# A change to a kernel

A Trainium2 kernel in raw Bass. Each change is traced through the code before it is run; then its result is given, and at the end why.

## The inputs

From the reference program:

~~~python
D_MODEL = 1024
BATCH = 1
SEQ = 512
DEPTH = 1
HEAD_DIM = D_MODEL // 16
RET_HEADS = 8
NSA_HEADS = 8
NSA_KV_GROUPS = 2
HEADS_PER_GROUP = NSA_HEADS // NSA_KV_GROUPS
RET_WIDTH = RET_HEADS * HEAD_DIM
NSA_WIDTH = NSA_HEADS * HEAD_DIM
MIX_WIDTH = RET_WIDTH + NSA_WIDTH
KV_WIDTH = NSA_KV_GROUPS * HEAD_DIM
RET_CHUNK = 128
RET_ROPE_BASE = 10000.0
NSA_ROPE_BASE = 500000.0
ROPE_DIM = HEAD_DIM // 4
CMP_BLOCK = 32
CMP_STRIDE = 16
CMP_HIDDEN = 256
SLC_BLOCK = 64
SLC_TOPK = 16
WINDOW = 512
NSA_QBLK = 64
NEG = -1e30
BIG = 1e9
EPS = 1e-6
SPLITS = (RET_WIDTH, RET_WIDTH, RET_WIDTH, RET_WIDTH, NSA_WIDTH, 6 * KV_WIDTH, 3 * NSA_HEADS, NSA_WIDTH)
PROJ_WIDTH = sum(SPLITS)
CHUNK = 64
HEAD_DIM_2 = 64
H_SB = 8
H_CH = 8
W_SB = H_SB * HEAD_DIM_2
W_CH = H_CH * HEAD_DIM_2
MIX_WIDTH_2 = W_SB + W_CH
LOOKBACK = 8
BAND = (LOOKBACK + 1) * CHUNK
REL_CLIP = 128
Q_BLOCK = 128
D_FF = 2816
PLE_DIM = 256
NEG_INF = -1e30
_drawn_inputs = setup_inputs
def setup_inputs(seed=0):
    out = dict(first_inputs(seed))
    for name, value in second_inputs(seed + 1).items():
        if name != "x":
            out[name + "_2"] = value
    return out
def setup_inputs(seed=0):
    import zlib
    import numpy as np
    out = dict(_drawn_inputs(seed))
    spreads = {}
    factors = {'g_post': 2.729,
     'cmp_pe_k': 8.0,
     'cmp_w1_k': 2.773,
     'cmp_w2_k': 2.838,
     'cmp_pe_v': 4.865,
     'rel_bias_2': 8.0,
     'g_ffn2_pre_2': 2.855,
     'g_ffn2_post_2': 4.161}
    for name, (base, spread) in spreads.items():
        noise = np.random.default_rng([zlib.crc32(name.encode()), seed]).standard_normal(out[name].shape)
        drawn = base * np.exp(spread * noise) if base else spread * noise
        out[name] = __import__('jax').numpy.asarray(drawn.astype(out[name].dtype))
    for name, factor in factors.items():
        out[name] = (out[name] * factor).astype(out[name].dtype)
    return out
~~~

## The kernel

This version passes the check below. Parts that the changes do not touch are left out, as marked.

~~~python
from contextlib import ExitStack
import numpy as np
import concourse.bass as bass
from concourse import mybir
P = 128
SEQ = 512
DM = 1024
KT = DM // P
TT = SEQ // P
HD = 64
NH = 8
FF = 2816
# ... lines 13 to 37 left out
HALF = SEQ // 2
# ... lines 39 to 47 left out
def build(nc, a):
    with ExitStack() as ctx:
# ... lines 50 to 52 left out
        OFF_X = base
# ... lines 54 to 61 left out
        X = at("X", OFF_X, [P, KT, SEQ])
# ... lines 63 to 123 left out
        T = [at(f"T{n}", OFF_T + n * 2 * KB, [P, SEQ]) for n in range(12)]
# ... lines 125 to 140 left out
        CONST = small("CONST", [P, 5, P])
        IDENT, SWAP, ONES, CENTER, HEAD_ONES = (CONST[:, n, :] for n in range(5))
# ... lines 143 to 165 left out
        B = [nc.alloc_psum_tensor(f"B{n}", [P, SEQ], F32) for n in range(6)]
# ... lines 167 to 187 left out
            def mark(self, ins):
                self.n += 1
                ins.then_inc(self.sem, 1)
                return ins
        def wait(eng, s, value):
            if value > 0:
                eng.wait_ge(*((s.sem, s.base + value) if isinstance(s, Event) else (s, value)))
# ... lines 195 to 229 left out
        E = {n: Event(n) for n in (
            "silu_c converted ada_dot gain_cols x_sq angle sines x_stats u_t u_hi u_lo "
            "y_copy y_sq y_sum y_st y_ln y_rstd y_t x_new nu_hi nu_lo n_sq n_sum n_st n_ln n_rstd half "
# ... lines 233 to 236 left out
            "sb_z sb_m sb_l sb_sp sb_spm sb_sph sb_spl sb_zz sb_p sb_pm sb_hi sb_lo sb_pv "
            "p5_q p5_hi p5_lo p5_vhi p5_vlo rt_tr rt "
            "pt_hi pt_lo pp ep pl_s".split())}
        E["x_rstd"] = Event("", E["silu_c"], 1)
        pl_y, at_x, at_m, at_hi, at_lo = (Event(n) for n in "pl_y at_x at_m at_hi at_lo".split())
        f_g, f_s, f_u, f_h, f_hh, f_hl = (sem(n) for n in "f_g f_s f_u f_h f_hh f_hl".split())
        NSA = {n: Event("nsa_" + n) for n in "s max exp rec sc tr hi lo pv".split()}
        BAND = {n: Event("", NSA[n], 64) for n in "s max exp rec sc tr hi lo pv".split()}
        SBN = {n: Event("sbn_" + n) for n in "y sq sum st ln std m hi lo".split()}
        BDN = {n: Event("", SBN[n], {"y": 8, "st": 2, "sum": 2, "ln": 1, "std": 1}.get(n, 4)) for n in "y sq sum st ln std m hi lo".split()}
        R_RING = [T[0], T[1], T[8], T[9]]
        S_RING = [T[0], T[1], T[6], T[7], T[8], T[9], W_S[0], W_S[1]]
        T_RING = [T[10], T[11], T[0], T[1]]
        R_BANK = [B[3], B[4], B[5], B[6]]
        GN_BANK = [B[2], B[2], B[2], B[6]]
        cmp_mask = Event("", E["cmp_dup"], 2)
        S_BANK, PT_BANK = [B[2], B[3], B[4], B[5]], [B[6], B[7]]
        SP_RING, P_RING = ([T[n] for n in ring] for ring in ((2, 3, 8, 9), (4, 5, 10, 11)))
        Q_RING = [T[8], T[9], T[6], T[7]]
        ROT_AT = [d for d in range(32) if P1_KIND[d] == ROT]
        P1_ROT = {d: r for r, d in enumerate(ROT_AT)}
        ROT_DONE = {d + (4 if d < 12 else 1): r for d, r in P1_ROT.items()}
        ROT_HI = ([(QRH[:, j, :], 1.0) for j in range(4)] + [(KRH[:, j, :], 1.0) for j in range(4)]
                  + [(QNH[:, j, :], SCALE) for j in range(4)] + [(KNH[:, j, :], 1.0) for j in range(2)])
        ROT_LO = ([QRL[:, j, :] for j in range(4)] + [KRL[:, j, :] for j in range(4)]
                  + [QNL[:, j, :] for j in range(4)] + [KNL[:, j, :] for j in range(2)])
        P5_KIND = ([None] * 8 + [TOK] * 4) * 2
        P5_HI = [W[:, j, :] for W in (QAH, KAH, QBH, KBH) for j in range(4)]
        P5_LO = [W[:, j, :] for W in (QAL, KAL, QBL, KBL) for j in range(4)]
# ... lines 266 to 271 stand in the diff
        for phase, d0 in (("p2", D_P2), ("d1", D_D1 + 16), ("p6", D_P6), ("d2", D_D2 + 16), ("pg", D_PG)):
            for m in range(8):
                PHASE_OF[d0 + m] = (phase, m)
        P5_PAIRS = (((3, 2), (0, 1), D_P5 + 8, (VAH, VAL)), ((1, 0), (6, 7), D_P5 + 8, (VAH, VAL)),
                    ((0, 1), (6, 7), D_P5 + 20, (VBH, VBL)), ((2, 3), (6, 7), D_P5 + 20, (VBH, VBL)))
        VALUE_STEPS = {0: [(0, k) for k in range(6)] + [(1, k) for k in range(6)] + [(0, 6), (0, 7), (1, 6), (1, 7)],
                       1: [(0, 0), (0, 1), (1, 0), (1, 1), (0, 2), (0, 3), (1, 2), (1, 3), (0, 4), (0, 5), (0, 6), (0, 7)]
                          + [(1, k) for k in range(4, 8)],
                       2: [(0, k) for k in range(6)] + [(1, k) for k in range(4)] + [(0, 6), (0, 7)] + [(1, k) for k in range(4, 8)]}
        VALUE_STEPS[3] = VALUE_STEPS[1]
        P5_STEPS = ([("v", pair, s, k) for pair in (0, 1) for s, k in VALUE_STEPS[pair]]
                    + [("f", i, 0, k) for i in range(8) for k in range(KT)]
                    + [("v", pair, s, k) for pair in (2, 3) for s, k in VALUE_STEPS[pair]])
        def first_step(n):
            return min(6 + 4 * min(n, 16) + 3 * max(0, min(n - 16, 16)) + 4 * max(0, n - 32), len(P5_STEPS))
        ROUND_OF = {step: n for n in range(36) for step in range(first_step(n) if n else 0, first_step(n + 1))}
        P5_ENDS = [(ROUND_OF[e] + 1, kind, i, s) for e, (kind, i, s, k) in enumerate(P5_STEPS) if k == KT - 1]
        P5_EVICT = {n: 8 + i for n, kind, i, s in P5_ENDS if kind == "f"}
        V_TILES = [(n, P5_PAIRS[i][0][s], P5_PAIRS[i][1][s], P5_PAIRS[i][3], i % 2 == 1 and s == 1)
                   for n, kind, i, s in P5_ENDS if kind == "v"]
        P5_SPLIT = {5: 12, 6: 13, 8: 14, 9: 15, 11: 16, 13: 17, 15: 18, 16: 19, 19: 20, 21: 21, 24: 22, 26: 23}
        vb_done = Event("", E["rt_tr"], 1)
        SQ_SLOT, SQ_SUMS, SQ_LEFT = {SBN["y"]: (0, 1, 0, 0), BDN["y"]: (0, 1, 2, 3)}, {SBN["y"]: ((1, 0), (1, 0)), BDN["y"]: ((1, 0), (2, 1))}, {SBN["y"]: (1, 0), BDN["y"]: (2, 3)}
        x_kept = nc.dram_tensor("x_kept", (DM, SEQ), F32).ap()
        def x_halves(x):
            return [(X[:, 4 * k:4 * k + 4, :], x[4 * k * P:(4 * k + 4) * P].rearrange("(k p) n -> p k n", p=P)) for k in range(2)]
        def sb_bank(n):
            return B[2 + n % 4]
        def sb_unit(u):
# ... lines 301 to 331 left out
        def _(sp):
# ... lines 333 to 350 left out
            for k in range(2):
                sp.dma_start(X[:, 4 * k:4 * k + 4, :],
# ... lines 353 to 366 left out
            for t in (8, 9):
                for k in range(KT):
                    wait(sp, E["x_new"], 8 * t + k + 1)
                    sp.dma_start(a["out"][k * P:(k + 1) * P, cols_of(t)], X[:, k, cols_of(t)]).then_inc(out_done, 16)
            sp.wait_ge(out_done, 16 * 2 * KT)
        @block.gpsimd
        def _(pool):
# ... lines 374 to 378 left out
            wait(pool, E["u_t"], KT)
            fetch(DECAY[:, :, :], a["decay"], decay_here)
            def scale_weights(units, tag, between=lambda n: None):
                for n, x in enumerate(units):
                    between(n)
                    wait(pool, tag["rec"], n + 1)
                    w, rec = S_RING[n % 8][:, 0:x["L"]], RECS[:, n % 8:n % 8 + 1]
                    if x["gate"] is None:
                        ins = nc.gpsimd.tensor_scalar(w, w, rec, CONST[:, 2, 0:1], ALU.mult, ALU.mult)
                    else:
                        ins = nc.gpsimd.tensor_scalar(w, w, rec, x["gate"], ALU.mult, ALU.mult)
                    tag["sc"].mark(ins)
            pool.wait_ge(mm, D_P2)
            for kv in range(2):
                fetch(W1[:, kv, :, :], a["w1"][kv], (w1_here, w1_rest)[kv])
            wait(pool, E["ret_p"], 32)
            fetch(W2K[:, :, :, :], a["w2k"], w2_here)
            fetch(W2V[:, :, :], a["w2v"], w2_here)
            scale_weights(NSA_UNITS, NSA)
            wait(pool, E["gn_g"], 4)
            wait(pool, at_m, 4)
            for k in range(2):
                fetch(X[:, 4 * k:4 * k + 4, :], a["x"][4 * k * P:(4 * k + 4) * P].rearrange("(k p) n -> p k n", p=P), x_again)
            def sum_y(t, k):
                h = cols_of(t)
                wait(pool, E["y_sq"], 8 * t + k + 1)
                if k >= 2:
                    wait(pool, E["y_sum"], 6 * t + k - 1)
# ... lines 407 to 418 stand in the diff
                        sum_y(t + 1, k)
                    else:
                        sum_n(t, k)
            SHORT = [("y", 1), ("y", 2), ("n", 1), ("y", 3), ("n", 2), ("y", 4), ("n", 3), ("n", 4), ("y", 5),
                     ("y", 6), ("n", 5), ("n", 6)]
            for k in range(1, 7):
                sum_y(0, k)
            sums(0, SHORT)
            for k in range(1, 7):
                sum_n(1, k)
            for k in range(1, 7):
                sum_y(2, k)
            sums(2, SHORT)
            for k in range(1, 7):
                sum_n(3, k)
            def drop_later(tile, done):
                done.mark(nc.gpsimd.affine_select(out=tile[:, 0:P], in_=tile[:, 0:P], pattern=[[1, P]],
                                                  compare_op=ALU.is_gt, fill=0.0, base=0, channel_multiplier=-1))
            def sb_later(u):
                wait(pool, E["sb_sp"], u + 1)
                drop_later(SP_RING[u % 4], E["sb_spm"])
                h, kj = sb_unit(u)
                wait(pool, E["sb_spm"], u + 1)
                wait(pool, E["sb_zz"], 8 * (u // 8 - (kj == 3)))
                E["sb_sph"].mark(nc.gpsimd.tensor_copy(sb_soft_tiles(h, kj)[0], SP_RING[u % 4][:, 0:sb_len(u)]))
            def sb_later_weights(u):
                wait(pool, E["sb_p"], u + 1)
                drop_later(P_RING[u % 4], E["sb_pm"])
            def sum_squares(tag, k):
# ... lines 448 to 450 left out
                tag["sum"].mark(nc.gpsimd.tensor_tensor(SQA[:, to, :], SQA[:, more, :], SQA[:, to, :], ALU.add))
            wait(pool, E["nu_lo"], 32)
# ... lines 453 to 494 left out
        def _(act):
            chain = Chain(act, "act_chain")
            def f(out, in_, func, **kw):
                return nc.scalar.activation(out, in_, func, **kw)
# ... lines 499 to 502 left out
            def hi_of_weights(d):
                act.wait_ge(raw_here[d % SLOTS], 16 * (d // SLOTS + 1))
                if d in PHASE_OF:
                    phase, m = PHASE_OF[d]
                    hi = kept_weights(phase, m)[0]
                    if phase in ("d1", "d2"):
                        act.wait_ge(mm, d - m - (8 if m < 5 else 0))
                    f(hi[:, :], RAW[:, d % SLOTS, 0:hi.shape[1]], ACT.Copy).then_inc(w_hi, 1)
                else:
                    f(WH[:, d % SLOTS, :], RAW[:, d % SLOTS, :], ACT.Copy).then_inc(w_hi, 1)
            def y_square(t, m, src):
                if m >= 2:
                    wait(act, E["y_sum"], 6 * t + max(1, m - 2))
                E["y_sq"].mark(f(T[8 + m % 2][:, cols_of(t)], src, ACT.Square))
            def y_out(t, n, bank, Y, m=None):
                m = n if m is None else m
                y_square(t, n, bank[:, cols_of(t)])
                E["y_copy"].mark(f(Y[:, m, cols_of(t)], bank[:, cols_of(t)], ACT.Copy))
            def y_rms(t):
                wait(act, E["y_st"], 2 * t + 2)
                E["y_ln"].mark(f(T[7][:, cols_of(t)], B[4][:, cols_of(t)], ACT.Ln, scale=1.0 / DM, bias=EPS))
                wait(act, E["y_ln"], t + 1)
                E["y_rstd"].mark(f(T[7][:, cols_of(t)], T[7][:, cols_of(t)], ACT.Exp, scale=-0.5))
            def n_rms(t):
                wait(act, E["n_st"], 2 * t + 2)
                E["n_ln"].mark(f(T[6][:, cols_of(t)], B[5][:, cols_of(t)], ACT.Ln, scale=1.0 / DM, bias=EPS))
                wait(act, E["n_ln"], t + 1)
                E["n_rstd"].mark(f(T[6][:, cols_of(t)], T[6][:, cols_of(t)], ACT.Exp, scale=-0.5))
            def next_hi(t, k, scale):
                h = cols_of(t)
                wait(act, E["x_new"], 8 * t + k + 1)
                if scale is None:
# ... lines 535 to 544 stand in the diff
            def rms(bank, tile):
                wait(act, E["x_stats"], KT + 2)
                E["x_rstd"].mark(f(tile[:, :], bank[:, :], ACT.Ln, scale=1.0 / DM, bias=EPS))
                wait(act, E["x_rstd"], 1)
                E["x_rstd"].mark(f(tile[:, :], tile[:, :], ACT.Exp, scale=-0.5))
            for dst, src, here in ((VECS[:, :], a["vecs"], vecs_here),
                                   (ONES, a["const"][:, 2, :], vecs_here),
                                   (COLS[:, :], a["cols"], pos_here),
                                   (POSI[:, :], a["positions"].partition_broadcast(P), pos_here)):
                act.dma_start(dst, src).then_inc(here, 16)
            act.wait_ge(c_here, 16)
            E["silu_c"].mark(f(CROW[0:1, :], CROW[0:1, :], ACT.Silu))
            table_set(EXP_LN_SET)
            for k in range(KT):
                act.wait_ge(x_here if k < 4 else x_rest, 16)
                squares(X[:, k, :], k)
            rms(B[5], T[6])
            hi_of_weights(0)
            def u_high(k):
                wait(act, E["u_t"], k + 1)
                E["u_hi"].mark(f(UH[:, k, :], X[:, k, :], ACT.Identity, bias=MOD[:, k:k + 1]))
            for k in range(KT):
                u_high(k)
                if k < 7:
                    hi_of_weights(k + 1)
                if k == 3:
                    for dst, src in ((CONST[:, 0:2, :], a["const"][:, 0:2, :]), (CONST[:, 3:5, :], a["const"][:, 3:5, :]),
                                     (T[0][:, 0:4 * P], a["tri_mask"])):
                        act.dma_start(dst, src).then_inc(const_here, 16)
            wait(act, E["converted"], 2)
            act.wait_ge(tabs_here, 16 * 3)
            for d in range(32):
                if FIRST + 2 <= d + 2 < 32:
                    hi_of_weights(d + 2)
# ... lines 579 to 616 left out
            def gn_sq(p):
                wait(act, E["gn_g"], p + 1)
                wait(act, E["gn_v"], p)
                E["gn_sq"].mark(f(T[11][:, :], GN_BANK[p][:, :], ACT.Square))
# ... lines 621 to 671 left out
            def nsa_ahead(m):
# ... lines 673 to 702 left out
                if m == 37:
                    hi_of_weights(D_P2 + 4)
                    hi_of_weights(D_P2 + 5)
                if m in (29, 31):
                    hi_of_weights(D_P2 + (m - 29) // 2)
                if m == 35:
                    hi_of_weights(D_P2 + 2)
                    hi_of_weights(D_P2 + 3)
            softmax_pairs(NSA_UNITS, NSA, nsa_ahead)
            def project_out(phase, d0, t, scale, up):
                table_set(EXP_LN_SET)
                for m in range(8):
                    if m + 6 < 8:
                        hi_of_weights(d0 + m + 6)
                    wait(act, E["half"], 4 * t + m + 1)
                    y_out(t, m, B[uses[phase, m][0]], Y_H)
                    if phase == "p2" and 3 <= m < 7:
                        hi_of_weights(up + m - 3)
                y_rms(t)
                for m in range(8):
                    act.wait_ge(mm, d0 + m + 1)
                    if phase == "p6" and m == 0:
                        hi_of_weights(up)
                        hi_of_weights(up + 1)
                    elif phase == "p6" and m < 3:
                        hi_of_weights(up + m + 1)
                    y_out(t + 1, m, B[uses[phase, 8 + m][0]], Y_H)
                    for k in ((), (), (0,), (1, 2), (3, 4), (5,), (6,), (7,))[m]:
                        next_hi(t, k, scale)
                y_rms(t + 1)
# ... lines 733 to 745 stand in the diff
                    else:
                        act.wait_ge(f_h, n0 + j // 2 + 1)
                        f(HH[:, j // 2, :], T[5][:, :], ACT.Copy).then_inc(f_hh, 1)
                c4 = d0 // 4
                with act.Fori(1, 11) as i:
                    for j in range(4):
                        nxt = (j + 2) % 4
                        act.wait_ge(raw_here[nxt], i * 16 + 16 * (c4 + 1 + (j >= 2)))
                        f(WH[:, nxt, :], RAW[:, nxt, :], ACT.Copy).then_inc(w_hi, 1)
                        if j % 2 == 0:
                            act.wait_ge(f_g, i * 2 + (n0 + j // 2 + 1))
                            f(T[2 + j // 2][:, :], T[j // 2][:, :], ACT.Silu).then_inc(f_s, 1)
                        else:
                            act.wait_ge(f_h, i * 2 + (n0 + j // 2 + 1))
                            f(HH[:, i * 2 + j // 2, :], T[5][:, :], ACT.Copy).then_inc(f_hh, 1)
            def mlp_down(d0, t, scale):
                table_set(EXP_LN_SET)
                for c in range(16):
                    hi_of_weights(d0 + c + 2)
                    if scale is None and c == 8:
                        act.wait_ge(ple_here, 16)
                        E["pt_hi"].mark(f(PTH[:, :, :], PLT[:, :, :], ACT.Copy))
                for m in range(8):
                    if m + 2 < 8:
                        hi_of_weights(d0 + 16 + m + 2)
                    wait(act, E["half"], 4 * t + m + 1)
                    y_out(t, m, B[DOWN_BANK[m]], Y_U)
                hi_of_weights(d0 + 24)
                hi_of_weights(d0 + 25)
                for n, m in enumerate(SECOND_HALF):
                    act.wait_ge(mm, d0 + 16 + n + 1)
                    y_out(t + 1, n, B[DOWN_BANK[m]], Y_U, m)
                    if scale is not None and n < 2:
                        hi_of_weights(d0 + 26 + n)
                    if n == 0:
                        y_rms(t)
                    for k in ((), (), (0,), (1, 2), (3,), (4,), (5,), (6, 7))[n]:
                        next_hi(t, k, scale)
                    if scale is None and n in (2, 4):
                        hi_of_weights(D_PG + n // 2 - 1)
            project_out("p2", D_P2, 0, VECS[:, V_F1PRE:V_F1PRE + 8], D_F1)
            mlp_up(D_F1, 0, 1, VECS[:, V_F1PRE:V_F1PRE + 8])
            mlp_down(D_D1, 2, VECS[:, V_MPRE:V_MPRE + 8])
# ... lines 789 to 796 stand in the diff
                wait(act, E["sb_m"], u + 1)
                chain.done(f(z, z, ACT.Exp))
                E["sb_l"].mark(f(z, z, ACT.Ln, bias=1.0))
            def sb_weights(u):
                L = sb_len(u)
                wait(act, E["sb_zz"], u + 1)
                wait(act, E["sb_lo"], u - 3)
                E["sb_p"].mark(f(P_RING[u % 4][:, 0:L], sb_bank(u)[:, 0:L], ACT.Exp))
            def sb_weights_hi(u):
                L = sb_len(u)
                wait(act, E["sb_pm"], u + 1)
                wait(act, E["sb_pv"], u - 3)
                E["sb_hi"].mark(f(AHS[:, u % 4, 0:L], P_RING[u % 4][:, 0:L], ACT.Copy))
            for c in range(8):
                if c >= 2:
                    hi_of_weights(D_P5 + c + 2)
                if c == 7:
                    hi_of_weights(D_P5 + 10)
                wait(act, E["p5_q"], c + 1)
                E["p5_hi"].mark(f(P5_HI[c], T[c % 2][:, :], ACT.Copy))
            hi_of_weights(D_P5 + 11)
            def head_out(tag, h, Y, done, count):
                p = h // 2
                wait(act, done, count)
                tag["y"].mark(f(Y[pair_rows(h), p, :], B[h % 2][0:HD, :], ACT.Copy))
                if h % 2 == 1:
                    wait(act, tag["y"], h + 1)
                    if tag is SBN:
                        wait(act, tag["sum"], p - 1)
                    tag["sq"].mark(f(SQA[:, SQ_SLOT[tag["y"]][p], :], Y[:, p, :], ACT.Square))
# ... lines 827 to 834 left out
            def stick_breaking(n):
# ... lines 836 to 853 left out
                if n in P5_SPLIT:
                    hi_of_weights(D_P5 + P5_SPLIT[n])
# ... lines 856 to 859 left out
            def band_ahead(m):
# ... lines 861 to 870 left out
                if m == 16:
                    hi_of_weights(D_P6)
                if m == 19:
                    hi_of_weights(D_P6 + 1)
                    hi_of_weights(D_P6 + 2)
            softmax_pairs(BAND_UNITS, BAND, band_ahead)
            for m in range(3, 6):
                hi_of_weights(D_P6 + m)
# ... lines 879 to 884 left out
            for m in range(KT + 2):
# ... lines 886 to 895 left out
                if m in (6, 9):
                    hi_of_weights(D_PG + m // 3)
            for n in range(17):
                if n >= 1:
                    u = n - 1
                    wait(act, pl_y, n)
                    y_square(8 + u // 8, u % 8, YE[:, u % 8, cols_of(8 + u // 8)])
                if n < 16:
                    m, t = n % 8, 8 + n // 8
                    if n < 8:
                        wait(act, E["half"], 32 + n + 1)
# ... lines 907 to 909 left out
                    E["pl_s"].mark(f(T[m % 2][:, cols_of(t)], B[uses["pg", n][0]][:, cols_of(t)], ACT.Sigmoid))
                    if n < 4:
                        hi_of_weights(D_PG + 4 + n)
# ... lines 913 to 918 left out
        def _(dve):
# ... lines 920 to 922 left out
            def lo_of_weights(d):
                dve.wait_ge(w_hi, d + 1)
                if d in PHASE_OF:
                    hi, lo = kept_weights(*PHASE_OF[d])
                    tt(lo[:, :], RAW[:, d % SLOTS, 0:hi.shape[1]], hi[:, :], ALU.subtract).then_inc(w_lo, 1)
                else:
                    tt(WL[:, d % SLOTS, :], RAW[:, d % SLOTS, :], WH[:, d % SLOTS, :], ALU.subtract).then_inc(w_lo, 1)
            def next_u(t, n, Y, gain, scale, last_stage=False):
                h = cols_of(t)
# ... lines 932 to 934 left out
                if 1 <= n <= KT:
                    k = n - 1
                    wait(dve, E["y_t"], 8 * t + k + 1)
                    E["x_new"].mark(stt(X[:, k, h], T_RING[k % 4][:, h], gain[:, k:k + 1], X[:, k, h], ALU.mult, ALU.add))
                if n >= 2 and not last_stage:
                    k = n - 2
                    wait(dve, E["nu_hi"], 8 * t + k + 1)
                    if scale is None:
                        E["nu_lo"].mark(tt(UL[:, k, h], X[:, k, h], UH[:, k, h], ALU.subtract))
                    else:
                        E["nu_lo"].mark(stt(UL[:, k, h], X[:, k, h], scale[:, k:k + 1], UH[:, k, h], ALU.mult, ALU.subtract))
            E["converted"].mark(v.memset(UH[:, KT - 1, :].bitcast(F32), 0.0))
            def reduced(r, q):
                chain.done(ts(q, r, 1.0 / TWO_PI, ROUND, ALU.mult, ALU.add))
                chain.done(ts(q, q, ROUND, None, ALU.subtract))
                for part in TWO_PI_PARTS:
                    chain.done(stt(r, q, -part, r, ALU.mult, ALU.add))
# ... lines 952 to 955 left out
            def modulation(k):
# ... lines 957 to 960 left out
                chain.done(tt(MOD[:, k:k + KT + 1:KT], DOTS[:, k:k + KT + 1:KT], VECS[:, V_BADA + k:V_BADA + k + KT + 1:KT], ALU.add))
                E["gain_cols"].mark(stt(GS[:, k:k + 1], MOD[:, KT + k:KT + k + 1], 1.0, VECS[:, V_GPRE + k:V_GPRE + k + 1],
                                        ALU.add, ALU.mult))
            def gate_modulation(first, end):
# ... lines 965 to 970 left out
                chain.done(tt(MOD[:, first:end], DOTS[:, first:end], VECS[:, V_BADA + first:V_BADA + end], ALU.add))
            def u_scaled(k):
                wait(dve, E["gain_cols"], k + 1)
                E["u_t"].mark(stt(X[:, k, :], X[:, k, :], GS[:, k:k + 1], T[6][:, :], ALU.mult, ALU.mult))
            def u_low(k):
                wait(dve, E["u_hi"], k + 1)
                E["u_lo"].mark(stt(UL[:, k, :], X[:, k, :], MOD[:, k:k + 1], UH[:, k, :], ALU.add, ALU.subtract))
# ... lines 978 to 989 left out
            lo_of_weights(0)
            u_low(0)
            u_low(1)
            lo_of_weights(1)
            for k in range(2, KT):
                modulation(k)
                u_scaled(k)
                if k < 6:
                    lo_of_weights(k)
                u_low(k)
            v.tensor_copy(CROW[:, :], CROW_P[:, :])
            for d in range(6, 8):
                lo_of_weights(d)
# ... lines 1003 to 1007 left out
            def finish_tables(n):
# ... lines 1009 to 1011 left out
                chain.done(ts(T[2 * n][:, :], T[2 * n][:, :], -2.0, 1.0, ALU.mult, ALU.add))
            for d in range(32):
# ... lines 1014 to 1016 left out
                if r is not None:
# ... lines 1018 to 1023 left out
                    E["q_rot"].mark(tt(T[10][:, :], T[10][:, :], T[11][:, :], ALU.add))
                if FIRST + 2 <= d + 2 < 32:
                    lo_of_weights(d + 2)
# ... lines 1027 to 1038 left out
                if kind == CMP:
# ... lines 1040 to 1042 left out
                    for g in range(2):
                        rows = slice(64 * g, 64 * g + 64)
                        tok = bank[rows, :].rearrange("p (n r) -> p r n", r=16)
                        for l2 in range(2):
                            for part in range(2):
                                pe = PE2[rows, kv, 16 * part + l2:16 * part + 16:2]
                                ins = tt(FC[kv][64 * l2:64 * l2 + 64, 8 * part:8 * part + 8, g, :],
                                         tok[:, l2:16:2, part:part + NC],
                                         pe.unsqueeze(2).broadcast_to([64, 8, NC]), ALU.add)
# ... lines 1052 to 1059 left out
            def compressed_keys_values():
                wait(dve, E["cmp_kv"], 1)
                for g in range(2):
# ... lines 1063 to 1065 left out
                    chain.done(tt(KCF[rows, 0, 0:NC], KCF[rows, 1, 0:NC], KCF[rows, 2, 0:NC], ALU.add))
# ... lines 1067 to 1120 left out
            def compressed_softmax(m):
                if m == 3:
                    for g in range(2):
                        wait(dve, E["cmp_s"], g + 1)
                        cmp_mask.mark(tt(SCB[:, :, 4 * g:4 * g + 4, :], B[g][:, :].rearrange("p (i h k) -> p i h k", i=TT, h=4),
                                              over_heads(0, 4), ALU.add))
                if m == 4:
                    wait(dve, cmp_mask, 2)
                    chain.done(v.tensor_reduce(mx, SCB[:, :, :, :], AX.X, ALU.max))
                if m == 5:
                    E["cmp_sub"].mark(tt(SCB[:, :, :, :], SCB[:, :, :, :], mx.unsqueeze(3).broadcast_to([P, TT, NH, 32]), ALU.subtract))
                if m == 7:
                    wait(dve, E["cmp_exp"], 1)
                    chain.done(v.tensor_reduce(sm, SCB[:, :, :, :], AX.X, ALU.add))
# ... lines 1135 to 1140 left out
            def softmax_pairs(units, tag, ahead):
                N = len(units) // 2
                for m in range(N + 6):
                    ahead(m)
                    if m < N:
                        for s in range(2):
# ... lines 1147 to 1149 left out
                            if units[u]["bias"] is None:
                                ins = v.tensor_reduce(top, S[:, 0:L], AX.X, ALU.max, negate=True)
                            else:
                                wait(dve, tag["tr"], u - 7)
                                dve.wait_ge(*((bias_here, 32) if units[u]["h"] < 2 else (bias_rest, 32 if units[u]["h"] < 4 else 96)))
                                ins = v.tensor_tensor_reduce(S_RING[u % 8][:, 0:L], S[:, 0:L], units[u]["bias"], -1.0, 3.0e38,
                                                             ALU.add, ALU.min, top)
# ... lines 1157 to 1169 left out
            def nsa_ahead(m):
# ... lines 1171 to 1184 left out
                        p = m // 36 + 2 * s
                        wait(dve, at_x, 4 * (m // 36) + 3 + s)
                        at_m.mark(tt(T[10 + s][:, :], T[10 + s][:, :], RG[:, 1, p, :], ALU.mult))
                if m in (21, 37):
                    for s in range(2):
                        p = m // 37 + 2 * s
                        wait(dve, at_hi, 2 * (m // 37) + s + 1)
                        at_lo.mark(tt(UL[:, 4 + p, :], T[10 + s][:, :], UH[:, 4 + p, :], ALU.subtract))
                if m in (30, 32):
                    lo_of_weights(D_P2 + (m - 30) // 2)
                if m in (35, 37):
                    lo_of_weights(D_P2 + 2 + (m - 35) // 2)
            softmax_pairs(NSA_UNITS, NSA, nsa_ahead)
            def project_out(d0, t, gain, scale, up):
                for m in range(6 if t else 4, 8):
                    lo_of_weights(d0 + m)
                if t == 0:
                    for j in range(4):
                        lo_of_weights(up + j)
                dve.wait_ge(x_again, 32 if t == 0 else 64)
                wait(dve, E["y_rstd"], t + 1)
                for n in range(KT + 2):
                    next_u(t, n, Y_H, gain, scale)
                    if t and n >= 6:
                        lo_of_weights(up + n - 6)
                wait(dve, E["y_rstd"], t + 2)
                for n in range(KT + 2):
                    next_u(t + 1, n, Y_H, gain, scale)
# ... lines 1213 to 1226 stand in the diff
                        dve.wait_ge(f_hh, at_n)
                        tt(HL[:, j // 2, :], T[5][:, :], HH[:, j // 2, :], ALU.subtract).then_inc(f_hl, 1)
                        dve.wait_ge(f_hl, at_n)
                with dve.Fori(1, 11) as i:
                    for j in range(4):
                        nxt = (j + 2) % 4
                        dve.wait_ge(w_hi, i * 4 + (d0 + j + 3))
                        tt(WL[:, nxt, :], RAW[:, nxt, :], WH[:, nxt, :], ALU.subtract).then_inc(w_lo, 1)
                        at_n = n0 + j // 2 + 1
                        dve.wait_ge(mm, i * 4 + (d0 + j + 1))
                        if j % 2 == 0:
                            tt(T[j // 2][:, :], B[j][:, :], T[6][:, :], ALU.mult).then_inc(f_g, 1)
                        else:
                            tt(T[4][:, :], B[j][:, :], T[6][:, :], ALU.mult).then_inc(f_u, 1)
                            dve.wait_ge(f_u, i * 2 + at_n)
                            dve.wait_ge(f_s, i * 2 + at_n)
                            tt(T[5][:, :], T[4][:, :], T[2 + j // 2][:, :], ALU.mult).then_inc(f_h, 1)
                            dve.wait_ge(f_hh, i * 2 + at_n)
                            tt(HL[:, i * 2 + j // 2, :], T[5][:, :], HH[:, i * 2 + j // 2, :], ALU.subtract).then_inc(f_hl, 1)
                            dve.wait_ge(f_hl, i * 2 + at_n)
            def mlp_down(d0, t, gain, scale):
                for c in range(22):
                    lo_of_weights(d0 + c + 2)
                    if scale is None and c == 8:
                        wait(dve, E["pt_hi"], 1)
                        E["pt_lo"].mark(tt(PTL[:, :, :], PLT[:, :, :], PTH[:, :, :], ALU.subtract))
                lo_of_weights(d0 + 24)
                lo_of_weights(d0 + 25)
                if scale is not None:
                    lo_of_weights(d0 + 26)
                wait(dve, E["y_rstd"], t + 1)
                for n in range(KT + 2):
                    next_u(t, n, Y_U, gain, scale)
                    if scale is not None and n == KT + 1:
                        lo_of_weights(d0 + 27)
                    if scale is None and n in (4, 6):
                        lo_of_weights(D_PG + n // 2 - 2)
# ... lines 1264 to 1289 left out
            for c in range(8):
                if c >= 2:
                    lo_of_weights(D_P5 + c + 2)
                if c == 7:
                    lo_of_weights(D_P5 + 10)
# ... lines 1295 to 1304 left out
            lo_of_weights(D_P5 + 11)
            def stick_breaking(n):
# ... lines 1307 to 1325 left out
                if n - 1 in P5_SPLIT:
                    lo_of_weights(D_P5 + P5_SPLIT[n - 1])
# ... lines 1328 to 1337 left out
            def band_ahead(m):
# ... lines 1339 to 1345 left out
                if m == 17:
                    lo_of_weights(D_P6)
                if m == 19:
                    lo_of_weights(D_P6 + 1)
                    lo_of_weights(D_P6 + 2)
            softmax_pairs(BAND_UNITS, BAND, band_ahead)
            for m in range(3, 6):
                lo_of_weights(D_P6 + m)
# ... lines 1354 to 1364 left out
            for n in range(KT + 2):
                next_u(7, n, Y_U, SC, None)
                if n in (6, 9):
                    lo_of_weights(D_PG + n // 3)
            PLE_GAIN = VEC2[:, V2_PLE:V2_PLE + 8]
            for n in range(16):
                m, h = n % 8, cols_of(n // 8)
                wait(dve, E["pl_s"], n + 1)
                pl_y.mark(tt(YE[:, m, h], EP[:, m, h], T[m % 2][:, h], ALU.mult))
                if n < 4:
                    lo_of_weights(D_PG + 4 + n)
                if n == 9:
                    wait(dve, E["y_rstd"], 9)
                if 10 <= n < 16:
                    next_u(8, n - 10, YE, PLE_GAIN, None, last_stage=True)
            for n in range(6, KT + 1):
                next_u(8, n, YE, PLE_GAIN, None, last_stage=True)
            wait(dve, E["y_rstd"], 10)
            for n in range(KT + 1):
                next_u(9, n, YE, PLE_GAIN, None, last_stage=True)
        @block.tensor
        def _(pe):
            mat = nc.tensor.matmul
            def stats(k, bank):
                wait(pe, E["x_sq"], k + 1)
                E["x_stats"].mark(mat(bank[:, :], ONES, SQ[:, k % 4, :], start=(k == 0), stop=(k == KT - 1)))
            def y_stats(t):
                h = cols_of(t)
                wait(pe, E["y_sum"], 6 * t + 6)
                if t in (3, 7):
                    wait(pe, E["y_copy"], 8 * t + 8)
                E["y_st"].mark(mat(B[4][:, h], ONES, T[7][:, h], start=True, stop=False))
# ... lines 1397 to 1407 stand in the diff
            def wtile(W, d, n, width=P):
                return W[:, d % SLOTS, n * width:(n + 1) * width]
            def bank_of(phase, n):
                bank, freed = uses[phase, n]
                if freed is not None:
                    wait(pe, *freed)
                return B[bank]
            def feature_chunk(d, out, uh, ul):
                pe.wait_ge(w_lo, d + 1)
                for k in range(KT):
                    ins = mm3(out[:, :], wtile(WH, d, k), wtile(WL, d, k), uh(k), ul(k), k == 0, k == KT - 1)
                ins.then_inc(mm, 1)
            def first_chunks():
                pe.wait_ge(w_lo, 1)
                keep_clock(12, KEPT[KEPT_AT["p1"][0]][0][:, 0:SEQ], B[4])
                for k, d in FIRST_STEPS:
                    wait(pe, E["u_lo"], k + 1)
                    pe.wait_ge(w_lo, d + 1)
                    hi, lo = kept_weights("p1", d) if d < 4 else (WH[:, d % SLOTS, :], WL[:, d % SLOTS, :])
                    ks = slice(k * P, (k + 1) * P)
                    ins = mm3((bank_of("p1", d) if k == 0 else B[d])[:, :], hi[:, ks], lo[:, ks], UH[:, k, :], UL[:, k, :],
                              k == 0, k == KT - 1)
                    if k == KT - 1:
                        ins.then_inc(mm, 1)
            def half_chunk(d, out, uh, ul, t, done, ready=None, between=None, tiles=range(KT)):
                h = cols_of(t)
                hi, lo = kept_weights(*PHASE_OF[d]) if d in PHASE_OF else (WH[:, d % SLOTS, :], WL[:, d % SLOTS, :])
                pe.wait_ge(w_lo, d + 1)
# ... lines 1436 to 1446 left out
            def u_ready(t):
                return lambda k: wait(pe, E["nu_lo"], 8 * t + k + 1)
# ... lines 1449 to 1462 left out
            for n in range(2):
                cols = slice(n * SEQ, (n + 1) * SEQ)
                E["x_stats"].mark(mat(CROW_P[:, cols], ONES[0:1, :], CROW[0:1, cols], start=True, stop=True))
# ... lines 1466 to 1485 left out
            def compress_hidden(part):
                kv, hf = part // 8, part // 4 % 2
                for lp in range(4 * (part % 4), 4 * (part % 4) + 4):
                    ins = mat(B[7][:, (2 * kv + hf) * 64:(2 * kv + hf) * 64 + 62], W1[:, kv, lp, hf * P:(hf + 1) * P],
                              FC[kv][:, lp, :, :], start=(lp == 0), stop=(lp == 15))
                return ins
            def compress_second():
                pe.wait_ge(w2_here, 32)
                wait(pe, E["cmp_silu"], 1)
                for swapped in range(2):
                    for hf in range(2):
                        mat(B[7][:, 64 * swapped:64 * swapped + 62], W2K[:, hf, swapped, :], HIDT[:, 0, hf, :],
                            start=(hf == 0), stop=(hf == 1))
                wait(pe, E["cmp_dup"], 2)
                for g in range(2):
                    for hf in range(2):
                        ins = mat(B[7][:, P + HD * g:P + HD * (g + 1)], HV4[:, hf, g, :, :], W2V[:, hf, :],
                                  start=(hf == 0), stop=(hf == 1))
                E["cmp_kv"].mark(ins)
            def score_pair(outs, fixed, moving, stop, start=True):
                for x, y in ((0, 0), (0, 1), (1, 0)):
                    ins = [mat(outs[s], fixed[s][x], moving[s][y], start=start and x + y == 0, stop=stop and x == 1) for s in range(2)]
                return ins
            def gn_c(p):
                wait(pe, E["gn_x"], 2 * p + 2)
                wait(pe, E["gn_ln"], p) if p < 3 else wait(pe, E["ret_p"], 32)
                E["gn_c"].mark(mat(GN_BANK[p][:, :], CENTER, T[10][:, :], start=True, stop=True))
            def gn_v(p):
                wait(pe, E["gn_sq"], p + 1)
                E["gn_v"].mark(mat(GN_BANK[p][:, :], HEAD_ONES, T[11][:, :], start=True, stop=True))
# ... lines 1516 to 1551 left out
            def softmax_pairs(units, tag, ahead, first):
                N = len(units) // 2
                for m in range(N + 4):
                    ahead(m)
                    if m < N:
# ... lines 1557 to 1561 left out
                        for S, x in zip(outs, pair):
                            tag["s"].mark(mat(S[:, L - P:L], IDB[:, :], x["mask"], start=False, stop=True))
# ... lines 1564 to 1625 left out
            def nsa_last(m, s):
                return mat(B[s][0:HD, :], BD[:, s, m // 8, :], PTC[:, s, :], start=False, stop=True, skip_group_check=True)
# ... lines 1628 to 1630 left out
            def project_out(phase, d0, t, uh, ul, bank_free, then, ready):
# ... lines 1632 to 1636 left out
                for m in range(6):
                    half_chunk(d0 + m, B[uses[phase, m][0]], uh, ul, t, E["half"], ready=ready if m == 0 else None, tiles=range(4, KT))
                for m in range(6, 8):
                    half_chunk(d0 + m, bank_of(phase, m), uh, ul, t, E["half"])
# ... lines 1641 to 1662 left out
            def mlp_down(phase, d0, t, hidden):
# ... lines 1664 to 1677 left out
                for n in range(16):
                    m, h = SECOND_HALF[n - 8] if n >= 8 else n, cols_of(n // 8)
# ... lines 1680 to 1690 left out
                    E["half"].mark(ins) if n < 8 else ins.then_inc(mm, 1)
# ... lines 1692 to 1715 left out
            def sb_later_sums(u):
# ... lines 1717 to 1719 left out
                for tile in range(kj, 4):
                    w = SEQ - P * tile
                    for n, part in enumerate(sb_soft_tiles(h, tile)):
                        ins = mat(sb_bank(u)[:, L - w:L], TRI[:, 0 if tile == kj else 1, :], part,
# ... lines 1724 to 1739 left out
            def heads_stats(tag, bank):
                for n, slot in enumerate(SQ_LEFT[tag["y"]]):
                    wait(pe, *((tag["sum"], 2), (tag["sq"], 4))[n])
                    tag["st"].mark(mat(bank[:, :], ONES, SQA[:, slot, :], start=n == 0, stop=n == 1))
# ... lines 1744 to 1820 left out
            for n in range(16):
                m = n % 8
                half_chunk(D_PG + m, bank_of("pg", n), *u_in, 6 + n // 8, E["half"] if n < 8 else mm,
# ... lines 1824 to 1826 left out
def constants():
# ... lines 1828 to 1839 left out
    inv = lambda base, half: np.power(np.float32(base), -np.arange(half, dtype=np.float32) / half)
# ... lines 1841 to 1919 left out
~~~

## The check

Each version is built for the chip and then run in the instruction-level simulator with its race detector on. The run must end, and the outputs must be finite and agree with the reference within bounds. A version can fail by a data race, a semaphore race, a deadlock, NaN or inf, wrong values, a read of memory that it has not written, or a refusal by the build. The simulator fills memory that was never written with NaN and refuses most reads of bytes that still belong to an earlier tile.

## Change 1, to the kernel above

~~~diff
--- before.py
+++ after.py
@@ -266,6 +266,9 @@
         P5_SCALE = ([SCALE] * 4 + [1.0] * 4) * 2
         def cols_of(t):
             return slice(HALF * (t % 2), HALF * (t % 2) + HALF)
+        def n_square(t, k):
+            tile, half = (2 + k % 2, t % 2) if t % 2 == 0 else ((4, 1), (2, 0), (2, 1), (5, 0), (5, 1), (6, 1), (8, 1), (3, 1))[k]
+            return T[tile][:, HALF * half:HALF * half + HALF]
         def kept_weights(phase, m):
             return (TAIL_H[m], TAIL_L[m]) if phase in ("d1", "d2") else KEPT[KEPT_AT[phase][m]]
         PHASE_OF = {d: ("p1", d) for d in range(4)}
@@ -407,12 +410,14 @@
                 E["y_sum"].mark(nc.gpsimd.tensor_tensor(T[7][:, h], T[8][:, h] if k == 1 else T[7][:, h],
                                                         T[8 + k % 2][:, h], ALU.add))
             def sum_n(t, k):
-                h, c = cols_of(t), t
-                wait(pool, E["n_sq"], 8 * c + k + 1)
+                h = cols_of(t)
+                if t % 2 == 1 and k == 1:
+                    wait(pool, E["nu_lo"], 8 * t + KT)
+                wait(pool, E["n_sq"], 8 * t + k + 1)
                 if k >= 2:
-                    wait(pool, E["n_sum"], 6 * c + k - 1)
-                E["n_sum"].mark(nc.gpsimd.tensor_tensor(T[4][:, h], T[2][:, h] if k == 1 else T[4][:, h],
-                                                        T[2 + k % 2][:, h], ALU.add))
+                    wait(pool, E["n_sum"], 6 * t + k - 1)
+                E["n_sum"].mark(nc.gpsimd.tensor_tensor(T[4][:, h], n_square(t, 0) if k == 1 else T[4][:, h],
+                                                        n_square(t, k), ALU.add))
             def sums(t, order):
                 for who, k in order:
                     if who == "y":
@@ -535,10 +540,11 @@
                     E["nu_hi"].mark(f(UH[:, k, h], X[:, k, h], ACT.Copy))
                     return
                 E["nu_hi"].mark(f(UH[:, k, h], X[:, k, h], ACT.Copy, scale=scale[:, k:k + 1]))
-                c = t
-                if k >= 2:
-                    wait(act, E["n_sum"], 6 * c + max(1, k - 2))
-                E["n_sq"].mark(f(T[2 + k % 2][:, h], X[:, k, h], ACT.Square))
+                if t % 2 == 1 and k == 1:
+                    wait(act, E["n_sum"], 6 * t)
+                if t % 2 == 0 and k >= 2:
+                    wait(act, E["n_sum"], 6 * t + max(1, k - 2))
+                E["n_sq"].mark(f(n_square(t, k), X[:, k, h], ACT.Square))
             def squares(src, k):
                 wait(act, E["x_stats"], k - 1 if k >= 4 else 0)
                 return E["x_sq"].mark(f(SQ[:, k % 4, :], src, ACT.Square))
@@ -733,13 +739,12 @@
             def mlp_up(d0, n0, t, scale):
                 for k in range(KT):
                     next_hi(t, k, scale)
-                    if k == 3:
-                        n_rms(t - 1)
+                n_rms(t - 1)
                 n_rms(t)
                 table_set(SILU_SET)
                 for j in range(4):
-                    if j >= 2:
-                        hi_of_weights(d0 + j + 2)
+                    if j < 2:
+                        hi_of_weights(d0 + j + 4)
                     if j % 2 == 0:
                         act.wait_ge(f_g, n0 + j // 2 + 1)
                         f(T[2 + j // 2][:, :], T[j // 2][:, :], ACT.Silu).then_inc(f_s, 1)
@@ -789,8 +794,7 @@
             y_rms(3)
             for k in range(KT):
                 next_hi(3, k, VECS[:, V_MPRE:V_MPRE + 8])
-                if k == 4:
-                    n_rms(2)
+            n_rms(2)
             n_rms(3)
             def sb_exp_log(u):
                 z = SP_RING[u % 4][:, 0:sb_len(u)]
@@ -1213,14 +1217,16 @@
                 wait(dve, E["n_rstd"], t + 2)
             def mlp_up(d0, n0):
                 for j in range(4):
-                    if j >= 2:
-                        lo_of_weights(d0 + j + 2)
                     at_n = n0 + j // 2 + 1
                     dve.wait_ge(mm, d0 + j + 1)
                     if j % 2 == 0:
                         tt(T[j // 2][:, :], B[j][:, :], T[6][:, :], ALU.mult).then_inc(f_g, 1)
+                        if j == 0:
+                            lo_of_weights(d0 + 4)
                     else:
                         tt(T[4][:, :], B[j][:, :], T[6][:, :], ALU.mult).then_inc(f_u, 1)
+                        if j == 1:
+                            lo_of_weights(d0 + 5)
                         dve.wait_ge(f_u, at_n)
                         dve.wait_ge(f_s, at_n)
                         tt(T[5][:, :], T[4][:, :], T[2 + j // 2][:, :], ALU.mult).then_inc(f_h, 1)
@@ -1397,11 +1403,11 @@
                 wait(pe, E["y_sq"], 8 * t + KT)
                 E["y_st"].mark(mat(B[4][:, h], ONES, T[9][:, h], start=False, stop=True))
             def n_stats(t):
-                h, c = cols_of(t), t
-                wait(pe, E["n_sum"], 6 * c + 6)
+                h = cols_of(t)
+                wait(pe, E["n_sum"], 6 * t + 6)
                 E["n_st"].mark(mat(B[5][:, h], ONES, T[4][:, h], start=True, stop=False))
-                wait(pe, E["n_sq"], 8 * c + KT)
-                E["n_st"].mark(mat(B[5][:, h], ONES, T[3][:, h], start=False, stop=True))
+                wait(pe, E["n_sq"], 8 * t + KT)
+                E["n_st"].mark(mat(B[5][:, h], ONES, n_square(t, KT - 1), start=False, stop=True))
             def keep_clock(n, operand, bank):
                 for _ in range(n):
                     mat(bank[:, :], operand[:, 0:P], operand, start=True, stop=True)
~~~

### Trace

1. The hunks in order.
- New helper `n_square(t, k)`: even t keeps T2/T3 in half 0; odd t spreads eight squares over T4h1, T2h0, T2h1, T5h0, T5h1, T6h1, T8h1, T3h1.
- Pool `sum_n`: reads through the helper; for odd t it first waits `nu_lo` at 8t+8.
- ACT `next_hi`: the `n_sum` ring wait is kept for even t; odd t has one wait, `n_sum` at 6t before k=1.
- ACT `mlp_up`: `n_rms(t - 1)` moves behind the k loop; `hi_of_weights(d0+4)` and `(d0+5)` move from j=2,3 to j=0,1.
- ACT before P5: `n_rms(2)` moves behind the loop.
- DVE `mlp_up`: `lo_of_weights(d0+4)`/`(d0+5)` move behind the products of j=0,1.
- PE `n_stats`: the second operand becomes `n_square(t, 7)`.

2. Arithmetic for t=1. Pool k=1 computes T4h1 = T4h1 + T2h0, squares 0 and 1. Then k=2..6 add T2h1, T5h0, T5h1, T6h1, T8h1. PE adds ONES times T4h1 and ONES times T3h1, square 7. All eight squares enter once, and all regions are distinct 256-column halves. In-place use of T4h1 is elementwise, with identical input and output. For t=0, squares 0 and 1 are T2h0 and T3h0, and k=7 is T3h0, as before. The sum is intact.

3. Can square (1,1) overwrite T2h0 while Pool still reads square (0,6)? ACT runs `wait(act, E["n_sum"], 6 * t)`, value 6, and Pool's sixth mark is the add of square (0,6). T3h0, which PE reads for t=0, is not touched by t=1, since k=7 goes to T3h1. Square (1,0) goes to T4h1 while the t=0 accumulator is T4h0. For t=3 the value is 18 = three groups of six, and the same halves hold. Ordered.

4. Does square (1,6) in T8h1 meet y squares? `y_square(1, m)` used T8h1 for m=0,2,4,6, and Pool read the last one in `sum_y(1, 6)`. `next_hi(1, 6)` waits `x_new` 15, which rests on `y_rstd` 2, hence `y_st` 4, which needs `y_sum` 12. All those reads are complete. T9h1 is read by `y_stats` but is not in the new list. T_RING is T10, T11, T0, T1: no overlap.

5. Does square (1,5) in T6h1 damage rstd? `n_rms(0)` writes T6h0 only, while `n_rms(1)` writes T6h1 after `n_st` 4, behind Pool's read of square 5. For t=3 the old rstd in T6h1 was read by the DVE products of the MLP, whose results lead through f_h and HH/HL to the down projection and to `x_new`. T5h0/T5h1 have ACT's HH copy, for which DVE waits by `f_hh`, and DVE's HL subtraction, which DVE itself follows with `dve.wait_ge(f_hl, ...)` before it produces any `x_new`; ACT waits on that `x_new`. T2h1 and T3h1 were last read by the DVE product that makes T5, before f_h. Each closes.

6. Does the later MLP write over these squares too soon? DVE writes T0, T1, T4 and T5 in `mlp_up` after `wait(dve, E["n_rstd"], t + 2)`; that rstd follows `n_st` and all Pool adds. ACT's Silu writes T2 and T3 after both `n_rms` calls; PE's read of T3h1 ends before `n_st` 4. Ordered.

7. Does the new Pool wait deadlock? `sum_n(1, 1)` waits `nu_lo` 16. Pool has already issued `sums(0, SHORT)`, which contains all six y sums for t=1, so `y_rstd` 2 and then `x_new` 9..16 can follow. ACT no longer waits for `n_sum` above 6 inside t=1, so `nu_hi` 16 is reached: the removed in-loop waits at k=2..6 would have cycled. DVE `next_u(1, n)` for n=0..9 marks `nu_lo` 9..16 before its rstd wait. For t=3 the wait is 32, equal to the later printed `wait(pool, E["nu_lo"], 32)`; for t=5 it is 48. The t=2/3 turnaround on DVE, the Pool order for t=4/5 and some PE order lie in left-out lines. `n_rms(t - 1)` used to stand after k=3 and now stands after k=7. A printed consumer of T6h0 before that does not exist: DVE's products start behind `n_rstd` t+2.

8. `n_rms` event values: `n_st` 2t+2 and `n_ln` t+1. Order t-1 then t remains, so the values remain 2, 4 for t=0, 1 and 6, 8 for t=2, 3.

9. Weight slots. SLOTS is four, judging by `nxt = (j + 2) % 4` and `raw_here[nxt]`. `hi_of_weights(d0+4)` writes the WH slot that chunk d0 used, so PE must have ended d0. Earlier, ACT reached it after f_g and f_h, behind `mm` d0+2. Now ACT issues it at j=0 before `act.wait_ge(f_g, n0+1)`, and (d0+5) at j=1 after f_g only, which shows `mm` d0+1, not d0+2. What else orders it? ACT has passed `n_rms(t)`, whose `n_st` mark comes from PE. The Trainium skill's TensorE page says matmuls start and complete in program order, so if `n_stats(t)` is issued after chunks d0 and d0+1, `n_st` closes both writes. That PE order is in PE's left-out `mlp_up` body. `raw_here` helps only if SP waits on `mm`, also left out.

10. What do the printed lines suggest about that order? Pool now holds the t=1 sums until `nu_lo` 16, the moment when all operands for the second halves are ready. A stats matmul placed ahead of the chunks would stall PE there; placed behind them it costs nothing. The new layout, with seven squares parked without recycling, fits stats issued behind the first four chunks. This supports the order without proving it.

11. DVE side: `lo_of_weights(d0+4)` follows `dve.wait_ge(mm, d0 + 1)` and (d0+5) follows `mm` d0+2, so the WL slots are free. It waits `w_hi` d0+5 after marking f_g; ACT's hi for it precedes its f_g wait. At j=1 ACT needs f_g and then issues hi(d0+5); DVE has already marked f_g. No cycle. The counts enter Fori unchanged: i=1, j=0 waits `w_hi` d0+7, chunk d0+6. WH of d0+6 is written after f_h n0+2, behind `mm` d0+4. Fine.

12. Weighing: the buffer spread, counts and waits close on printed lines. The riskiest new access is ACT's write of WH slot d0%4 at j=0, and slot (d0+1)%4 at j=1, against PE's reads. Its closing line is `wait(act, E["n_st"], 2 * t + 2)` in `n_rms(t)`, given PE issues `n_stats` behind those chunks. If it does not, and SP does not wait on `mm` either, a data race would come first. The printed evidence leans to a pass.

Verdict before the run: it passes the check (chance of passing: 72 in 100).

### Result

The version failed with a data race.

~~~text
PsumBankConflict: PSUM bank conflict (core 0): PE WRITE(B5) and the earlier Activation READ(B5) both use PSUM bank 5, partitions 0-31, and nothing orders them: the earlier instruction is Activation instruction #435 and engine PE is only synchronized with Activation instructions through #433.
Prior Instruction I-2410 : ACT Activation wait:S[n_st]>=2 out=[dt.float32@T6_181_set:[[512, 128], [1, 256]]] in=[dt.float32@B5_set:[[512, 128], [1, 256]], 0.000001, 0.0009765625, 0] func=ActivationFunctionType.Ln  update:S[n_ln]++1
Current Instruction I-9515 :  PE Matmult wait:S[n_sum]>=12 out=[dt.float32@B5_set+256:[[512, 128], [1, 256]]] in=[dt.float32@T4_179_set+256:[[512, 128], [1, 256]], dt.float32@CONST_199_set+256:[[640, 128], [1, 128]]] start_tensor_calc=True stop_tensor_calc=False tile_size=(128, 128) tile_position=(0, 0)  update:S[n_st]++1
~~~

## Trying a fix

The message names PE's first `n_stats(1)` matmul, which writes `B[5]` half 1 after `n_sum` 12, and ACT's Ln in `n_rms(0)`, which reads `B[5]` half 0 after `n_st` 2. The halves differ, but the PSUM bank and partitions are the same. Formerly ACT issued that Ln after k == 3 of `next_hi(1, k)`, so the squares behind `n_sum` 12 were ordered after it. The move of `n_rms(t - 1)` behind the loop lost this. `n_sum` 12, and Pool's `nu_lo` 16 behind it, reach ACT only up to `nu_hi` 16, #433; square 7 is #434 and the Ln #435. Even the later `n_sq` 16 precedes the Ln. Moving `n_rms(2)` makes the same slip at t = 3. PE can wait for the Ln's own mark, `n_ln` t. In `n_stats` one wait serves every t and keeps both moves.

~~~diff
--- before.py
+++ after.py
@@ -1405,4 +1405,5 @@
             def n_stats(t):
                 h = cols_of(t)
+                wait(pe, E["n_ln"], t)
                 wait(pe, E["n_sum"], 6 * t + 6)
                 E["n_st"].mark(mat(B[5][:, h], ONES, T[4][:, h], start=True, stop=False))
~~~

Each `n_rms` marks `n_ln` once, so count t closes the previous `n_rms` read of `B[5]`; at t = 0 no wait is emitted. The Ln of `n_rms(t - 1)` needs `n_st` 2t, from the earlier `n_stats(t - 1)`, and squares that wait only for `n_sum` 6t, so no cycle is visible. The main risk was hidden by this stop: ACT's earlier `hi_of_weights(d0 + 4)` and `(d0 + 5)` rest on an unprinted PE order. The likely order favours a pass. Chance of passing: 74 in 100.

The patched version passed the check.

The run confirms the patch, though not on a chip: the Ln's mark now orders PE, which cures the fault. The moves stay; odd-t statistics wait for that Ln, and even t needed no new wait. "the squares behind `n_sum` 12 were ordered after it" holds for squares 4 to 6, not 0 to 3. "squares that wait only for `n_sum` 6t" omits `x_new`. The weight order was a guess at left-out lines.

## Why change 1 failed

By the Trainium skill's PSUM page, two engines must not access one bank and quadrant at once, even in disjoint columns. Before the change, Pool's add of square (1,6) protected the read, since ACT issued that square after the Ln. If the two overlap, a chip raises an error and the read mostly returns wrong data. Whether timing makes them overlap was not run.

The trace in hindsight. Step 8 states the event values rightly but stopped short. It checked only "Order t-1 then t remains, so the values remain", and never asked what the moved `n_rms(t - 1)` had ordered. Step 7 looked only for consumers of T6h0 and ignored the Ln's input, `B[5][:, cols_of(t)]`. No step set that read against `n_stats(t)`, which writes the other half of the same bank.

The printed lines were enough to raise the doubt, though not to exclude a wait on `n_ln` in PE's left-out lines. Steps 2 and 3 treated distinct columns as distinct places in SBUF, which is right there; in PSUM the bank counts. Step 12 was false where it said "the buffer spread, counts and waits close on printed lines": no printed wait of PE covers the moved Ln. It also named the wrong access as the riskiest, and so the verdict was wrong.

Steps 9 and 10 spent the doubt on a WH slot race and argued PE's order from what would be efficient, which is no evidence. The patched version leaves those weight lines as they are and passes, so the check reports no such race.

To carry over. When an engine's access to PSUM is moved later past instructions whose completion another engine waits on, recompute whether that wait still orders it before each later access by the other engine to the same bank and quadrant, other columns included.
